# PEER feed-forward: 24 tokens instead of 16 handled by row gathers, with the dot, gather and round schedules and the SBUF sizes resized to match

A Trainium2 kernel in raw Bass, reviewed for correctness before it was run.

## The reference

~~~python
import math
import jax, jax.numpy as jnp
from jax import lax
import numpy as np
D_MODEL = 1024
BATCH = 1
SEQ = 256
DEPTH = 1
GRID_W = 64
N_DIFF_HEADS = 4
DIFF_HEAD_DIM = 64
DIFF_V_DIM = 2 * DIFF_HEAD_DIM
ROPE_THETA = 500000.0
ROPE_DIM = DIFF_HEAD_DIM // 4
Q_BLOCK = 128
N_NA_HEADS = 8
NA_HEAD_DIM = 64
NA_KR_MAX = 8
NA_KC = 16
A_QK_W = N_DIFF_HEADS * 2 * DIFF_HEAD_DIM
A_V_W = N_DIFF_HEADS * DIFF_V_DIM
B_W = N_NA_HEADS * NA_HEAD_DIM
IN_W = 2 * A_QK_W + A_V_W + 3 * B_W + 2 * D_MODEL
PEER_HEADS = 8
PEER_N_KEYS = 128
PEER_N_EXPERTS = PEER_N_KEYS * PEER_N_KEYS
PEER_QUERY_DIM = 256
PEER_TOPK = 16
PEER_TOKEN_BLOCK = 128
EPS = 1e-6
kernel_name = "hybrid_diffattn_natten_peer_block"
def rmsnorm(x, g):
    xf = x.astype(jnp.float32)
    y = xf * lax.rsqrt(jnp.mean(xf * xf, axis=-1, keepdims=True) + EPS)
    return (y * g.astype(jnp.float32)).astype(x.dtype)
def rope_tables(seq_len):
    inv_freq = ROPE_THETA ** (-jnp.arange(0, ROPE_DIM, 2, dtype=jnp.float32) / ROPE_DIM)
    ang = jnp.arange(seq_len, dtype=jnp.float32)[:, None] * inv_freq[None, :]
    return jnp.cos(ang), jnp.sin(ang)
def apply_partial_rope(x, cos, sin):
    xr, xp = x[..., :ROPE_DIM], x[..., ROPE_DIM:]
    half = ROPE_DIM // 2
    x1, x2 = xr[..., :half], xr[..., half:]
    c, s = cos.astype(x.dtype), sin.astype(x.dtype)
    rot = jnp.concatenate([x1 * c - x2 * s, x2 * c + x1 * s], axis=-1)
    return jnp.concatenate([rot, xp], axis=-1)
def differential_attention(q, k, v, lam, lam_init, subln_g):
    B, S, _ = v.shape
    H, d = N_DIFF_HEADS, DIFF_HEAD_DIM
    q = q.reshape(B, S, H, 2, d).transpose(0, 2, 3, 1, 4)
    k = k.reshape(B, S, H, 2, d).transpose(0, 2, 3, 1, 4)
    v = v.reshape(B, S, H, DIFF_V_DIM).transpose(0, 2, 1, 3)
    cos, sin = rope_tables(S)
    q = apply_partial_rope(q, cos, sin) * (d ** -0.5)
    k = apply_partial_rope(k, cos, sin)
    n_blocks = S // Q_BLOCK
    qb = q.reshape(B, H, 2, n_blocks, Q_BLOCK, d).transpose(3, 0, 1, 2, 4, 5)
    lam_v = lam.astype(v.dtype)
    def block(q_blk):
        s = jnp.einsum('bhmqd,bhmkd->bhmqk', q_blk, k).astype(jnp.float32)
        p = jax.nn.softmax(s, axis=-1).astype(v.dtype)
        a = p[:, :, 0] - lam_v * p[:, :, 1]
        return jnp.einsum('bhqk,bhkv->bhqv', a, v)
    o = lax.map(block, qb)
    o = o.transpose(1, 0, 3, 2, 4).reshape(B, S, H, DIFF_V_DIM)
    o = rmsnorm(o, subln_g) * (1.0 - lam_init)
    return o.reshape(B, S, H * DIFF_V_DIM)
def neighbourhood_attention(q, k, v, rpb):
    B, S, _ = q.shape
    H, d = N_NA_HEADS, NA_HEAD_DIM
    rows = S // GRID_W
    kr = min(NA_KR_MAX, rows)
    def to_grid(t):
        return t.reshape(B, rows, GRID_W, H, d).transpose(0, 3, 1, 2, 4)
    qg = to_grid(q) * (d ** -0.5)
    kg, vg = to_grid(k), to_grid(v)
    cols = jnp.arange(GRID_W)
    col_start = jnp.clip(cols - NA_KC // 2, 0, GRID_W - NA_KC)
    col_idx = col_start[:, None] + jnp.arange(NA_KC)[None, :]
    col_bias_idx = col_idx - cols[:, None] + (NA_KC - 1)
    def row_block(r):
        rs = jnp.clip(r - kr // 2, 0, rows - kr)
        k_rows = lax.dynamic_slice_in_dim(kg, rs, kr, axis=2)
        v_rows = lax.dynamic_slice_in_dim(vg, rs, kr, axis=2)
        k_nb = k_rows[:, :, :, col_idx, :]
        v_nb = v_rows[:, :, :, col_idx, :]
        q_r = lax.dynamic_index_in_dim(qg, r, axis=2, keepdims=False)
        row_bias_idx = rs + jnp.arange(kr) - r + (NA_KR_MAX - 1)
        bias = rpb[:, row_bias_idx[:, None, None], col_bias_idx[None, :, :]]
        bias = bias.transpose(0, 2, 1, 3)
        s = jnp.einsum('bhcd,bhicjd->bhcij', q_r, k_nb) + bias[None]
        s = s.astype(jnp.float32).reshape(B, H, GRID_W, kr * NA_KC)
        p = jax.nn.softmax(s, axis=-1).astype(v.dtype).reshape(B, H, GRID_W, kr, NA_KC)
        return jnp.einsum('bhcij,bhicjd->bhcd', p, v_nb)
    o = lax.map(row_block, jnp.arange(rows))
    return o.transpose(1, 0, 3, 2, 4).reshape(B, S, H * d)
def peer_ffn(x, w_query, sub_keys, expert_u, expert_v):
    B, S, D = x.shape
    TB, PH, K = PEER_TOKEN_BLOCK, PEER_HEADS, PEER_TOPK
    xt = x.reshape(B * S // TB, TB, D)
    def block(xb):
        q = (xb @ w_query).reshape(TB, PH, 2, PEER_QUERY_DIM // 2)
        s = jnp.einsum('thpd,hpkd->thpk', q, sub_keys).astype(jnp.float32)
        v_half, i_half = lax.top_k(s, K)
        cand = v_half[:, :, 0, :, None] + v_half[:, :, 1, None, :]
        cidx = i_half[:, :, 0, :, None] * PEER_N_KEYS + i_half[:, :, 1, None, :]
        top_s, pos = lax.top_k(cand.reshape(TB, PH, K * K), K)
        idx = jnp.take_along_axis(cidx.reshape(TB, PH, K * K), pos, axis=-1)
        g = jax.nn.softmax(top_s, axis=-1).astype(xb.dtype)
        u = expert_u[idx]
        a = jax.nn.gelu(jnp.einsum('td,thkd->thk', xb, u), approximate=False)
        return jnp.einsum('thk,thkd->td', g * a, expert_v[idx])
    return lax.map(block, xt).reshape(B, S, D)
def setup_inputs(seed: int = 0) -> dict:
    key = jax.random.key(seed)
    ks = jax.random.split(key, 20)
    f32 = jnp.float32
    nrm = lambda k, shape, scale: jax.random.normal(k, shape, f32) * scale
    return {
        "x": nrm(ks[0], (BATCH, SEQ, D_MODEL), 1.0),
        "w_in": nrm(ks[1], (DEPTH, D_MODEL, IN_W), D_MODEL ** -0.5),
        "w_proj_a": nrm(ks[2], (DEPTH, A_V_W, D_MODEL), A_V_W ** -0.5),
        "w_proj_b": nrm(ks[3], (DEPTH, B_W, D_MODEL), B_W ** -0.5),
        "w_out": nrm(ks[4], (DEPTH, D_MODEL, D_MODEL), D_MODEL ** -0.5),
        "norm_mix": 1.0 + nrm(ks[5], (DEPTH, D_MODEL), 0.02),
        "norm_ffn": 1.0 + nrm(ks[6], (DEPTH, D_MODEL), 0.02),
        "norm_final": 1.0 + nrm(ks[7], (D_MODEL,), 0.02),
        "lambda_q1": nrm(ks[8], (DEPTH, DIFF_HEAD_DIM), 0.1),
        "lambda_k1": nrm(ks[9], (DEPTH, DIFF_HEAD_DIM), 0.1),
        "lambda_q2": nrm(ks[10], (DEPTH, DIFF_HEAD_DIM), 0.1),
        "lambda_k2": nrm(ks[11], (DEPTH, DIFF_HEAD_DIM), 0.1),
        "diff_subln": 1.0 + nrm(ks[12], (DEPTH, DIFF_V_DIM), 0.02),
        "na_rpb": nrm(ks[13], (DEPTH, N_NA_HEADS, 2 * NA_KR_MAX - 1, 2 * NA_KC - 1), 0.1),
        "peer_w_query": nrm(ks[14], (DEPTH, D_MODEL, PEER_HEADS * PEER_QUERY_DIM), D_MODEL ** -0.5),
        "peer_sub_keys": nrm(ks[15], (DEPTH, PEER_HEADS, 2, PEER_N_KEYS, PEER_QUERY_DIM // 2), (PEER_QUERY_DIM // 2) ** -0.5),
        "peer_u": nrm(ks[16], (DEPTH, PEER_N_EXPERTS, D_MODEL), D_MODEL ** -0.5),
        "peer_v": nrm(ks[17], (DEPTH, PEER_N_EXPERTS, D_MODEL), 0.5),
    }
def reference(x, w_in, w_proj_a, w_proj_b, w_out, norm_mix, norm_ffn, norm_final,
              lambda_q1, lambda_k1, lambda_q2, lambda_k2, diff_subln, na_rpb,
              peer_w_query, peer_sub_keys, peer_u, peer_v):
    split_points = list(np.cumsum([A_QK_W, A_QK_W, A_V_W, B_W, B_W, B_W, D_MODEL])[:])
    h = x
    for l in range(DEPTH):
        lam_init = 0.8 - 0.6 * math.exp(-0.3 * l)
        lam = (jnp.exp(jnp.sum(lambda_q1[l].astype(jnp.float32) * lambda_k1[l].astype(jnp.float32)))
               - jnp.exp(jnp.sum(lambda_q2[l].astype(jnp.float32) * lambda_k2[l].astype(jnp.float32)))
               + lam_init)
        n = rmsnorm(h, norm_mix[l])
        proj = n @ w_in[l]
        qa, ka, va, qb, kb, vb, ga, gb = jnp.split(proj, split_points, axis=-1)
        y_a = differential_attention(qa, ka, va, lam, lam_init, diff_subln[l])
        y_b = neighbourhood_attention(qb, kb, vb, na_rpb[l])
        merged = (jax.nn.sigmoid(ga) * (y_a @ w_proj_a[l])
                  + jax.nn.sigmoid(gb) * (y_b @ w_proj_b[l]))
        h = h + merged @ w_out[l]
        h = h + peer_ffn(rmsnorm(h, norm_ffn[l]), peer_w_query[l], peer_sub_keys[l],
                         peer_u[l], peer_v[l])
    return rmsnorm(h, norm_final)
_drawn_inputs = setup_inputs
def setup_inputs(seed=0):
    import zlib
    import numpy as np
    out = dict(_drawn_inputs(seed))
    spreads = {}
    factors = {'norm_final': 2.866, 'lambda_k1': 4.413, 'lambda_q2': 4.713}
    for name, (base, spread) in spreads.items():
        noise = np.random.default_rng([zlib.crc32(name.encode()), seed]).standard_normal(out[name].shape)
        drawn = base * np.exp(spread * noise) if base else spread * noise
        out[name] = __import__('jax').numpy.asarray(drawn.astype(out[name].dtype))
    for name, factor in factors.items():
        out[name] = (out[name] * factor).astype(out[name].dtype)
    return out
~~~

## The kernel before

This version passed the check below.

Parts that the change does not touch are left out, as marked.

~~~python
from contextlib import ExitStack
import numpy as np
import concourse.bass as bass
from concourse import mybir
F32 = mybir.dt.float32
F32R = mybir.dt.float32r
U32 = mybir.dt.uint32
ALU = mybir.AluOpType
ACT = mybir.ActivationFunctionType
AX_X = mybir.AxisListType.X
P = 128
T = 256
TB = T // P
D = 1024
C = D // P
DH = 64
HA = 4
HB = 8
GRID_W, KC, KR_MAX = 64, 16, 8
ROWS = T // GRID_W
PH, NK, TOPK = 8, 128, 16
HP = PH * 2
EPS = 1e-6
LAM_INIT = 0.8 - 0.6 * float(np.exp(-0.0))
SCALE = DH ** -0.5
SINK = -3.0e38
MASKED = -1.0e30
T_QA, T_KA, T_VA = 0, HA, 2 * HA
T_QB = 3 * HA
T_KB, T_VB = T_QB + 4, T_QB + 8
T_GATE = T_QB + 12
T_PROJ = T_GATE + 16
T_OUT = T_PROJ + C
T_QUERY = T_OUT + C
T_U = T_QUERY + HP
NE_TILES = NK
T_V = T_U + NE_TILES
T_END = T_V + NE_TILES
RAW = 4
RING = 4
STORE_LAG = 5
LEAD = 3
UNROLL = 8
BY_BLOCK = 3
UNITS_A, UNITS_B = 8, 8
SLOT_A, SLOT_B = T_QB, T_GATE + 1
DVE_FRONT = (1, T_QUERY + 3)
ROPE_AT = {5: (0, 0), 6: (0, 1), 9: (1, 0), 10: (1, 1)}
BIAS_PARTS = 8
HALF_ROT = DH // 8
ROTATED = [(d + HALF_ROT) % (2 * HALF_ROT) if d < 2 * HALF_ROT else d for d in range(32)]
WARM = 12
N_COL = 2 * C + 1
WHOLE_LAG = 2
HALF = C // 2
RCOL_AT = 6
Y_AT = {T_GATE + 1: 0, T_GATE + 2: 1}
GTOK = 4
GSUB = 2
G_STEPS = (P - 16) // GTOK
G_FIRST = 41
G_LAST = G_FIRST + (G_STEPS - 1) // 3 * 8 + (G_STEPS - 1) % 3 * 3
ZERO_PARTS = 32
ZERO_COLS = NK * NK // ZERO_PARTS
HOTS = 4
DVE_LO = 16
EXP_AT = (11, 26)
TURN_AT = 39
LO_LEAD = 2
SCAN_LAG = 6
TINY = 1.0e-30
SHORT_X, SHORT_Y = 4, 4
N_CAND = SHORT_X * TOPK + (TOPK - SHORT_X) * SHORT_Y
APART = 16
NU = T - APART
GROUPS = 4
PER_GROUP = APART // GROUPS
DOTS_U = 12
RANKS_U = DOTS_U // GROUPS
DOT_TILES_U = (49, 55, 65, 68, 79, 84, 92, 97, 105, 111, 119, 124)
XROW_AT = 6
U_BUFS, V_BUFS = 4, 4
DOT_TILES = (10, 22, 38, 50)
DOT_GROUPS = (4, 7, 11, 14)
GELU_GROUPS = (2, 16)
SHARE_GROUPS = (3, 17)
ROW_TILES = (2, 9, 16, 23, 33, 39, 45, 51, 57, 63, 69, 75, 81, 87, 93, 99)
ROUND_TILES = (32, 56, 80, 104)
H_GROUP = 15
TAKE_GROUP = 28
PICK_TILE = 120
WIDE = 6
SLOT = P // GROUPS
def dot_at(i):
    return DOT_TILES_U.index(i) if i in DOT_TILES_U else None
def row_token(m):
    return m % GROUPS * PER_GROUP + m // GROUPS
def g_step_at(i):
    at = i - G_FIRST
    if at < 0 or at % 8 not in (0, 3, 6):
        return None
    k = at // 8 * 3 + at % 8 // 3
    return k if k < G_STEPS else None
CONST = {}
_at = 0
for _name, _n in (("ident", P), ("cos", T), ("sin", T), ("iota16", 16), ("mask", GRID_W), ("part", 1)):
    CONST[_name] = (_at, _at + _n)
    _at += _n
N_CONST = _at
def unit_slot(n):
    return SLOT_A + n if n < UNITS_A else SLOT_B + n - UNITS_A
def units_at(slot, lag):
    return [n for n in range(UNITS_A + UNITS_B) if unit_slot(n) + lag == slot]
def token_pair(t):
    return T_VA <= t < T_QB or T_VB <= t < T_GATE
def bank_of(t):
    return (t // 2) % 2 if token_pair(t) else t % 2
def last_use(t):
    return max((x for x in range(t) if bank_of(x) == bank_of(t)), default=None)
def evac_engine(t):
    dve = lambda x: T_QB <= x < T_VB or T_GATE <= x < T_QUERY
    same = [x for x in range(t + 1) if dve(x) == dve(t)]
    return dve(t), len(same)
def act_takings(t):
    return sum(not evac_engine(x)[0] for x in range(t))
def build(nc, stream, urows, vrows, const, keys, bias, lamv, gfin, h1_dram, x_dram, a_dram, g_dram, out):
    with ExitStack() as top:
        def psum(name, shape):
            return top.enter_context(nc.psum_tensor(name, shape, F32))
        def sem(name):
            return top.enter_context(nc.semaphore(name))
        def sbs(stack, name, shape, dt=F32):
            return stack.enter_context(nc.sbuf_tensor(name, shape, dt))
        raw = [sbs(top, f"raw{s}", [P, C, P]) for s in range(RAW)]
        whis = sbs(top, "whis", [P, RING, C, P], F32R)
        wlos = sbs(top, "wlos", [P, RING, C, P], F32R)
        whi = [whis[:, s] for s in range(RING)]
        wlo = [wlos[:, s] for s in range(RING)]
        with ExitStack() as front:
            cst = sbs(front, "cst", [P, N_CONST])
            xcol = sbs(front, "xcol", [P, N_COL + C * T])
            col = xcol[:, 0:N_COL]
            xT = xcol[:, N_COL:N_COL + C * T].rearrange("p (c t) -> p c t", t=T)
            rstd = sbs(front, "rstd", [P, T])
            ones = sbs(front, "ones", [P, P])
            nmx = sbs(front, "nmx", [P, 16, 2])
            zs = sbs(front, "zs", [P, 16, 2])
            rz = sbs(front, "rz", [P, 16, 2])
            lam = sbs(front, "lam", [P, 8])
            rcol = sbs(front, "rcol", [P, TB])
            ssA = sbs(front, "ssA", [P, 2, TB * HA])
            with ExitStack() as mixer:
                qkT = sbs(mixer, "qkT", [P, 16, T])
                gates = sbs(mixer, "gates", [P, 16, T])
                vtok = sbs(mixer, "vtok", [P, TB, 8, P])
                biasm = sbs(mixer, "biasm", [P, TB, HB, T])
                prob = sbs(mixer, "prob", [P, 2, 2, T])
                dif = sbs(mixer, "dif", [P, 2, T])
                probT = sbs(mixer, "probT", [P, 2, 2 * T])
                rtmp = sbs(mixer, "rtmp", [P, 2, T])
                oA = sbs(mixer, "oA", [P, TB, HA, P])
                oB = sbs(mixer, "oB", [P, TB, HA, P])
                yf = sbs(mixer, "yf", [P, HA, P])
                mtmp = sbs(mixer, "mtmp", [P, 2, T])
                mfull = sbs(mixer, "mfull", [P, 2, T])
                mhi = sbs(mixer, "mhi", [P, C, T], F32R)
                mlo = sbs(mixer, "mlo", [P, C, T], F32R)
                yhi = sbs(mixer, "yhi", [P, C, T], F32R)
                ylo = sbs(mixer, "ylo", [P, C, T], F32R)
            with ExitStack() as router:
                qp = sbs(router, "qp", [P, HP, T])
                qpad = sbs(router, "qpad", [P, 16, T])
                keysT = sbs(router, "keysT", [P, HP, NK])
                sc = sbs(router, "sc", [P, TB, HP, NK])
                scm = sbs(router, "scm", [P, TB, NK])
                top_v = sbs(router, "top_v", [P, TB, HP, TOPK])
                top_i = sbs(router, "top_i", [P, TB, HP, TOPK], U32)
                tpad = sbs(router, "tpad", [P, TB, HP, TOPK])
                cand = sbs(router, "cand", [P, TB, PH, N_CAND])
                candm = sbs(router, "candm", [P, TB, N_CAND])
                pick_v = sbs(router, "pick_v", [P, TB, PH, TOPK])
                pick_p = sbs(router, "pick_p", [P, 3, TB, PH, TOPK], U32)
                pick_f = sbs(router, "pick_f", [P, TB, PH, TOPK])
                ppad = sbs(router, "ppad", [P, 2, TB, PH, TOPK])
                pick_x = sbs(router, "pick_x", [P, 2, TB, PH, TOPK])
                gdiv = sbs(router, "gdiv", [P, P])
                gtmp = sbs(router, "gtmp", [P, PH * TOPK])
                eq = sbs(router, "eq", [P, PH * TOPK, TOPK])
                route = sbs(router, "route", [P, TB, 3, PH, TOPK])
                gsum = sbs(router, "gsum", [P, 2, TB, PH])
        G = sbs(top, "G", [P, NU - P, NK])
        held = sbs(top, "held", [P, 117, NK])
        vpair = sbs(top, "vpair", [P, RING, 2, NU], F32R)
        small = sbs(top, "small", [P, T - P - 122, NK])
        hot_more = sbs(top, "hot_more", [P, GSUB, P], F32R)
        ghot_more = sbs(top, "ghot_more", [P, GSUB, 2, P], F32R)
        def piece(at, n):
            return held[:, at:at + n, :].rearrange("p a b -> p (a b)")
        gring = [held[:, s, :] for s in range(4)]
        aring = [piece(4 + 2 * s, 2)[:, 0:NU] for s in range(4)]
        wfull = [piece(12 + 2 * s, 2)[:, 0:NU] for s in range(2)]
        urow = [piece(16 + 8 * s, 8) for s in range(U_BUFS + V_BUFS)]
        xrow = [piece(80 + 8 * s, 8) for s in range(4)]
        ysum = xrow[0][:, 0:512]
        shares = piece(112, 5)[:, 0:SLOT // 2 + APART * SLOT]
        shares_at = shares[:, SLOT // 2:].rearrange("p (j n) -> p j n", j=GROUPS)[:, :, 0:(PER_GROUP - 1) * (SLOT + 1) + 1:SLOT + 1]
        gpair = [vpair[:, s] for s in range(RING)]
        glo = [vpair[:, s, 0, :] for s in range(RING)]
        ghi = [vpair[:, s, 1, :] for s in range(RING)]
        uoff = small[:, 2, 0:APART].bitcast(U32)
        share1 = small[:, 2, APART:2 * APART]
        dots = small[:, 2, 2 * APART:3 * APART]
        chosen = [small[:, 3, q * APART:(q + 1) * APART] for q in range(2)]
        ident2 = small[:, 4, :]
        goff = small[:, 0, :].bitcast(U32)
        gval = small[:, 1, :].rearrange("p (h k) -> p h k", h=PH)
        fin = sbs(top, "fin", [P, 12])
        iota = sbs(top, "iota", [P, P])[:]
        with ExitStack() as uphase:
            xhi = sbs(uphase, "xhi", [P, C, T], F32R)
            xlo = sbs(uphase, "xlo", [P, C, T], F32R)
            routeT = sbs(uphase, "routeT", [P, 3, P])
            ghiT = sbs(uphase, "ghiT", [P, P], F32R)
            hot1 = sbs(uphase, "hot1", [P, HOTS - 1, GSUB, P], F32R)
            ghot = sbs(uphase, "ghot", [P, HOTS - 1, GSUB, 2, P], F32R)
            ast = [sbs(uphase, f"ast{s}", [P, T]) for s in range(2)]
        with ExitStack() as vphase:
            hT = sbs(vphase, "hT", [P, C, T])
            sq = sbs(vphase, "sq", [P, C, T])
            hg = sbs(vphase, "hg", [P, C, T])
            again = sbs(vphase, "again", [P, 1])
            epsc = sbs(vphase, "epsc", [P, 1])
            gfc = sbs(vphase, "gfc", [P, C])
        result = hT[:].rearrange("p (b x) t -> p b (x t)", b=TB)
        xtok = qpad[0:APART, 4:8, :].rearrange("p a t -> p (a t)")
        hots = [hot1[:, u] for u in range(HOTS - 1)] + [hot_more[:]]
        ghots = [ghot[:, u] for u in range(HOTS - 1)] + [ghot_more[:]]
        zeros = ghot[:].rearrange("p u t h i -> p (u t h i)").bitcast(F32)[:, 0:ZERO_COLS]
        g_parts = g_dram.rearrange("(n p f) o -> n p (f o)", p=P, f=ZERO_COLS)
        g_tiles = g_dram.rearrange("(n p f) o -> n p (f o)", p=P, f=P)
        picked = vrows.rearrange("n p c m -> (n p) (c m)")
        def K(name):
            a, b = CONST[name]
            return cst[:, a:b]
        ident = K("ident")
        pOO = psum("pOO", [P, 2, 512])
        pO = [pOO[:, 0, :], pOO[:, 1, :]]
        pSS = psum("pSS", [P, 2, 512])
        pS = [pSS[:, 0, :], pSS[:, 1, :]]
        pTT = psum("pTT", [P, 2, 512])
        pT = [pTT[:, 0, :], pTT[:, 1, :]]
        pG = [pSS, pTT]
        pMM = psum("pMM", [P, 2, 512])
        pM = [pMM[:, 0, :], pMM[:, 1, :]]
        wide_pairs = [pTT, pMM, pOO]
        wide = [wide_pairs[c // 2][:, c % 2, 0:2 * NU].rearrange("p (q n) -> p q n", q=2) for c in range(WIDE)]
        acc = [wide_pairs[c // 2][:, c % 2, NU:NU + T] for c in range(WIDE)] + [pS[1][:, q * T:(q + 1) * T] for q in range(2)]
        end7 = pM[1][:, 0:NU]
        ends = [[pSS[:, q, :] for q in range(2)], [pTT[:, q, :] for q in range(2)]]
        sums = [pO[0][:, 0:1], pM[0][:, 0:1]]
        raw_landed = [sem(f"raw_landed{s}") for s in range(RAW)]
        head_landed = sem("head_landed")
        second_hi = sem("second_hi")
        head_hi = sem("head_hi")
        head_lo = sem("head_lo")
        x_landed = [sem(f"x_landed{q}") for q in range(4)]
        const_landed = sem("const_landed")
        ones_ready = sem("ones_ready")
        squares_dve = sem("squares_dve")
        squares_added = sem("squares_added")
        bias_landed = sem("bias_landed")
        keys_landed = sem("keys_landed")
        hi_ready = sem("hi_ready")
        lo_ready = sem("lo_ready")
        tile_done = sem("tile_done")
        evac_act = sem("evac_act")
        evac_dve = sem("evac_dve")
        dve_order = sem("dve_order")
        squares = sem("squares")
        ssq_done = sem("ssq_done")
        meansq = sem("meansq")
        root = sem("root")
        normed = sem("normed")
        rstd_ready = sem("rstd_ready")
        rstd_turned = sem("rstd_turned")
        rcol_ready = sem("rcol_ready")
        gated = sem("gated")
        norm_hi = sem("norm_hi")
        norm_lo = sem("norm_lo")
        lam_sums = sem("lam_sums")
        lam_exps = sem("lam_exps")
        gain_hi = sem("gain_hi")
        gain_lo = sem("gain_lo")
        roped = sem("roped")
        bias_masked = sem("bias_masked")
        scores_done = sem("scores_done")
        scores_taken = sem("scores_taken")
        max_ready = sem("max_ready")
        exp_done = sem("exp_done")
        dif_ready = sem("dif_ready")
        probs_turned = sem("probs_turned")
        turned_taken = sem("turned_taken")
        pv_done = sem("pv_done")
        pv_taken = sem("pv_taken")
        ya_meansq = sem("ya_meansq")
# ... lines 306 to 369 left out
        out_stored = sem("out_stored")
        block = top.enter_context(nc.Block())
        @block.sync
        def _(sp):
# ... lines 374 to 424 left out
                j = dot_at(t - T_U + XROW_AT)
                if j is not None:
                    if j == 0:
                        sp.wait_ge(xtok_stored, 16)
                        sp.wait_ge(gbanks_free, 2)
                    load_xrow(j)
            for s in range(RAW):
                load(T_V + s, s, vrows[s:s + 1])
                i = NE_TILES + s - STORE_LAG
                store(i, i % 2)
                if s == 1:
                    for q in range(4):
                        sp.wait_ge(a_stored[q % 2], 16 * (q // 2 + 1))
                        sp.dma_start(aring[q], a_dram[q]).then_inc(a_landed[q], 16)
            def load_v(i, s):
                row = vrows[i] if isinstance(i, int) else vrows[bass.ds(i, 1)]
                sp.wait_ge(lo_ready, i + (T_V - RAW + 1))
                sp.dma_start(raw[s][:], row).then_inc(raw_landed[s], 16)
            def load_a(i, s):
                sp.wait_ge(w_ready, i - 3)
                sp.dma_start(aring[s], a_dram[bass.ds(i, 1)] if not isinstance(i, int) else a_dram[i]).then_inc(a_landed[s], 16)
                sp.dma_start(gring[s], g_tiles[bass.ds(i, 1)] if not isinstance(i, int) else g_tiles[i]).then_inc(g_landed[s], 16)
            for s in range(RAW):
                load_v(RAW + s, s)
                i = NE_TILES + RAW + s - STORE_LAG
                if i < NE_TILES:
                    store(i, i % 2)
                sp.wait_ge(a_stored[s % 2], 16 * ((RAW + s) // 2 + 1))
                load_a(RAW + s, s)
            for s in range(2):
                sp.wait_ge(a_stored[s], 16 * (NE_TILES // 2))
            def groups(first, end):
                with sp.Fori(first, end) as g:
                    for s in range(RAW):
                        load_v(g * RAW + s, s)
                        load_a(g * RAW + s, s)
            first = 2
            for j, end in enumerate(DOT_GROUPS):
                groups(first, end + 1)
                load_xrow(DOTS_U + j)
                first = end + 1
                if end == H_GROUP - 1:
                    sp.wait_ge(tile_done, T_V)
                    sp.wait_ge(g_done, 2 * G_STEPS)
                    sp.wait_ge(h1_stored, 16)
                    sp.dma_start(gfc[:], gfin).then_inc(final_landed, 16)
                    sp.dma_start(hT[:, 0:HALF, :], h1_dram[:, 0:HALF, :]).then_inc(final_landed, 16)
            groups(first, TAKE_GROUP)
            sp.dma_start(hT[:, HALF:C, :], h1_dram[:, HALF:C, :]).then_inc(final_landed, 16)
            groups(TAKE_GROUP, NE_TILES // RAW)
            for b in range(TB):
                if b < TB - 1:
                    sp.wait_ge(act_rows, b + 1)
                    sp.dma_start(out[:, b, 0:512], result[:, b, 0:512]).then_inc(out_stored, 16)
                sp.wait_ge(out_ready, b + 1)
                sp.dma_start(out[:, b, 512:D], result[:, b, 512:D]).then_inc(out_stored, 16)
            sp.wait_ge(out_stored, 16 * 2 * TB)
        @block.gpsimd
        def _(pool):
            pool.memset(ones[:], 1.0).then_inc(ones_ready, 1)
            pool.memset(zeros, 0.0).then_inc(zeros_ready, 1)
            def low(t, s):
                pool.wait_ge(hi_ready, t)
                pool.tensor_tensor(wlo[s], raw[s][:], whi[s].bitcast(F32), ALU.subtract).then_inc(lo_ready, 1)
            pool.wait_ge(lo_ready, DVE_FRONT[1])
            for t in range(DVE_FRONT[1], T_U + DVE_LO):
                low(t, t % RING)
            def gather_u(j):
                if j >= U_BUFS:
                    pool.wait_ge(dots_done, j - U_BUFS + 1)
                s = row_token(j)
                pool.indirect_dma_start(urow[j % U_BUFS], None, urows, bass.IndirectOffsetOnAxis(uoff[:, s:s + 1], 0)).then_inc(urow_landed[j % U_BUFS], 16)
            def gather_v(m):
                r = m // GROUPS
                if r:
                    pool.wait_ge(rounds_done, r)
                s = row_token(m)
                pool.indirect_dma_start(urow[U_BUFS + m % V_BUFS], None, picked, bass.IndirectOffsetOnAxis(uoff[:, s:s + 1], 0)).then_inc(urow_landed[U_BUFS + m % V_BUFS], 16)
            pool.wait_ge(g_zeroed, 16 * ZERO_PARTS)
            pool.wait_ge(offsets_ready, 1)
            pool.wait_ge(gates_ready, 1)
            for h in range(PH):
                if h == 2:
                    pool.wait_ge(uoff_ready, 1)
                    pool.wait_ge(gbanks_free, 2)
                if h >= 2:
                    gather_u(2 * (h - 2))
                    gather_u(2 * (h - 2) + 1)
                if h:
                    pool.wait_ge(g_scattered, 16 * TOPK * h)
                for k in range(TOPK):
                    n = h * TOPK + k
                    if h == 0:
                        pool.indirect_dma_start(g_dram, bass.IndirectOffsetOnAxis(goff[:, n:n + 1], 0), gval[:, h, k:k + 1], None).then_inc(g_scattered, 16)
                    else:
                        pool.indirect_dma_start(g_dram, bass.IndirectOffsetOnAxis(goff[:, n:n + 1], 0), gval[:, h, k:k + 1], None,
                                                compute_op=ALU.add).then_inc(g_scattered, 16)
            pool.wait_ge(g_scattered, 16 * PH * TOPK)
            for q in range(4):
                pool.dma_start(gring[q], g_tiles[q]).then_inc(g_first[q], 16)
            for i in range(ROW_TILES[-1] + 1):
                if i in DOT_TILES:
                    pool.wait_ge(tile_done, T_V + i)
                    gather_u(DOTS_U + DOT_TILES.index(i))
                if i in ROW_TILES:
                    pool.wait_ge(tile_done, T_V + i)
                    gather_v(ROW_TILES.index(i))
            pool.wait_ge(sq_done, 2)
            pool.tensor_tensor(sq[:, 2, :], sq[:, 2, :], sq[:, 3, :], ALU.add).then_inc(sq_folded, 1)
            pool.wait_ge(sq_paired, 1)
            pool.wait_ge(sq_folded, 1)
            pool.tensor_tensor(sq[:, 0, :], sq[:, 0, :], sq[:, 2, :], ALU.add).then_inc(sq_folded, 1)
        @block.scalar
        def _(act):
            def hi(t, s, turn):
                act.wait_ge(raw_landed[s], turn * 16)
                if not (isinstance(t, int) and t < RING):
                    act.wait_ge(tile_done, t - RING + 1)
                act.activation(whi[s], raw[s][:], ACT.Copy).then_inc(hi_ready, 1)
            def landings(t):
                return t // RAW + 1
            def hi_at(t):
                if t < T_END:
                    hi(t, t % RING, landings(t))
            def gained_hi(gain0, c):
                act.activation((yhi if gain0 else xhi)[:, c, :], xT[:, c, :], ACT.Copy, scale=col[:, gain0 + c:gain0 + c + 1]).then_inc(gain_hi, 1)
            def rms_root(k):
                act.wait_ge(meansq, k)
                act.activation(rstd[:], rstd[:], ACT.Sqrt).then_inc(root, 1)
            def normed_hi(c):
                act.wait_ge(normed, c + 1)
                act.activation(xhi[:, c, :], gates[:, c, :], ACT.Copy).then_inc(norm_hi, 1)
            def tanh_gate(j):
                act.wait_ge(evac_dve, evac_engine(T_GATE + j)[1])
                act.activation(gates[:, j, :], gates[:, j, :], ACT.Tanh, scale=0.5).then_inc(gated, 1)
            for q in range(2):
                at = slice(N_COL + 2 * q * T if q else 0, N_COL + (2 * q + 2) * T)
                act.dma_start(xcol[:, at], const["xcol"][:, at]).then_inc(x_landed[q], 16)
            act.preload_act_table(ACT.Sqrt)
            for c in range(C):
                act.wait_ge(x_landed[c // 2], 16)
                gained_hi(0, c)
            def raw_copy(k):
                act.wait_ge(tile_done, k + 1)
                act.activation(qkT[:, k, :], pO[k % 2][:, 0:T], ACT.Copy, scale=SCALE if k < HA else 1.0).then_inc(evac_act, 1)
            for half in range(2):
                part = slice(half * HALF, (half + 1) * HALF)
                act.wait_ge(raw_landed[1], 16)
                act.activation(whi[1][:, part], raw[1][:, part], ACT.Copy).then_inc(hi_ready if half else second_hi, 1)
            hi_at(2)
            raw_copy(0)
            act.activation(gates[:, 0:C // 2, :], xT[:, 0:C // 2, :], ACT.Square).then_inc(squares, 1)
            hi_at(3)
            for k in range(T_PROJ):
                if 0 < k < T_VA:
                    raw_copy(k)
                if k:
                    hi_at(k + LEAD)
                if k < T_VA:
                    if k == 3:
                        rms_root(1)
                        act.wait_ge(lam_sums, 1)
                        act.activation(lam[:, 2:4], lam[:, 0:2], ACT.Exp).then_inc(lam_exps, 1)
                elif token_pair(k) and k % 2:
                    act.wait_ge(tile_done, k + 1)
                    if k == T_VA + 1:
                        act.wait_ge(rcol_ready, 1)
                    v = k - 1 - T_VA if k < T_QB else k - 1 - T_VB + HA
                    for b in range(TB):
                        last = act.activation(vtok[:, b, v:v + 2, :], pO[bank_of(k)][:, b * 2 * P:(b + 1) * 2 * P].rearrange("p (v n) -> p v n", v=2),
                                              ACT.Copy, scale=rcol[:, b:b + 1])
                    last.then_inc(evac_act, 2)
                if k > T_GATE:
                    tanh_gate(k - 1 - T_GATE)
                for n in units_at(k - 1, 3):
                    if n < UNITS_A:
                        act.wait_ge(pv_done, n + 1)
                        act.activation(gates[:, n // 2, n % 2 * P:(n % 2 + 1) * P], pM[n % 2][:, 0:P], ACT.Square, accum_out=ssA[:, 1, n:n + 1])
                        act.activation(oA[:, n // HA, n % HA, :], pM[n % 2][:, 0:P], ACT.Copy).then_inc(pv_taken, 1)
                    else:
                        act.wait_ge(pv_done, n + 1)
                        act.activation(yhi[:, HA + (n - UNITS_A) % HA, (n - UNITS_A) // HA * P:((n - UNITS_A) // HA + 1) * P], pM[n % 2][:, 0:P], ACT.Copy).then_inc(yb_hi, 1)
                for n in units_at(k, 1):
                    if n >= UNITS_A:
                        act.wait_ge(inverse_ready, n - UNITS_A + 1)
                        for m in range(2):
                            act.activation(prob[:, n % 2, m, :], prob[:, n % 2, m, :], ACT.Copy, scale=rz[:, n, m:m + 1]).then_inc(prob_normed, 1)
                for n in units_at(k, 0):
                    act.wait_ge(max_ready, n + 1)
                    if n >= 2:
                        if n - 2 < UNITS_A:
                            act.wait_ge(dif_ready, n - 1)
                        else:
                            act.wait_ge(probs_turned, n - 1)
                    for m in range(2):
                        src = pS[m][:, 0:T] if n < UNITS_A else prob[:, n % 2, m, :]
                        act.activation(prob[:, n % 2, m, :], src, ACT.Exp, bias=nmx[:, n, m:m + 1],
                                       accum_out=zs[:, n, m:m + 1]).then_inc(exp_done, 1)
                if k == T_GATE - 1:
                    act.wait_ge(ya_meansq, 1)
                    act.activation(ssA[:, 0, :], ssA[:, 0, :], ACT.Sqrt).then_inc(ya_root, 1)
# ... lines 626 to 643 left out
            def take_scores(hp):
# ... lines 645 to 647 left out
                for b in range(TB):
                    last = act.activation(sc[:, b, hp, :], pS[hp % 2][:, b * NK:(b + 1) * NK], ACT.Copy, scale=rcol[:, b:b + 1])
                last.then_inc(sbank_taken, 1)
            for k in range(T_QUERY, T_U):
# ... lines 652 to 661 left out
                if j == C + 3:
                    act.wait_ge(norm_lo, C)
                    act.wait_ge(xtok_turned, 1)
                    act.activation(xtok.rearrange("p (b n) -> p b n", b=2), pTT[0:APART], ACT.Copy).then_inc(xtok_ready, 1)
            act.preload_act_table(ACT.Gelu)
            def gelu(i):
# ... lines 668 to 679 left out
            def u_tile(i):
# ... lines 681 to 696 left out
                if k is not None:
                    if k == 0:
                        act.wait_ge(h1_stored, 16)
                    act.wait_ge(g_done, k * 2 + 2)
                    act.activation(G[:, k * GTOK:(k + 1) * GTOK, :],
                                   pG[k % 2][:].rearrange("p b (t h i) -> p (b t) h i", t=GSUB, h=2)[:, :, 0], ACT.Copy).then_inc(g_copied, 1)
                if ahead is not None:
# ... lines 704 to 718 left out
            def gelu_dots(part):
                act.wait_ge(dots_done, APART if part else DOTS_U)
                at = slice(DOTS_U, APART) if part else slice(0, DOTS_U)
                act.activation(dots[:, at], dots[:, at], ACT.Gelu).then_inc(dots_gelu, 1)
            groups(1, GELU_GROUPS[0])
# ... lines 724 to 759 left out
        def _(dve):
# ... lines 761 to 1013 left out
            for q in range(2):
                dve.tensor_copy(chosen[q].rearrange("p (j q) -> p j q", j=GROUPS), ident.rearrange("p (j n) -> p j n", j=GROUPS)[:, :, q * SLOT // 2:q * SLOT // 2 + PER_GROUP])
            dve.tensor_copy(steps16, K("iota16"))
            for b in range(TB):
# ... lines 1018 to 1065 left out
                if b == 0:
                    flat = [route[:, 0, q].rearrange("p h k -> p (h k)") for q in range(2)]
                    link(dve.tensor_scalar(bases, flat[1], float(P), K("part"), ALU.mult, ALU.add))
                    dve.scalar_tensor_tensor(goff, flat[0], float(NK * P), bases, ALU.mult, ALU.add).then_inc(offsets_ready, 1)
                dve.wait_ge(pick_exp, b + 1)
                link(dve.tensor_reduce(gsum[:, 0, b], route[:, b, 2], AX_X, ALU.add))
# ... lines 1072 to 1079 left out
            link(dve.tensor_copy(routeT[:], pM[1][:, 0:3 * P].rearrange("p (a t) -> p a t", a=3)))
            dve.scalar_tensor_tensor(uoff, routeT[:, 0, P - APART:P], float(NK), routeT[:, 1, P - APART:P], ALU.mult, ALU.add).then_inc(uoff_ready, 1)
            link(dve.tensor_copy(share1, routeT[:, 2, P - APART:P]))
            whole, ratio = routeT[:, 2, :], gdiv[:]
            dve.tensor_copy(ghiT[:], whole).then_inc(gbanks_free, 1)
# ... lines 1085 to 1101 left out
            def add_low(k):
                dve.wait_ge(g_copied, k + 1)
                at = G[:, k * GTOK:(k + 1) * GTOK, :]
                dve.tensor_tensor(at, pG[k % 2][:].rearrange("p b (t h i) -> p (b t) h i", t=GSUB, h=2)[:, :, 1], at, ALU.add).then_inc(gbanks_free, 1)
            def dot(j):
# ... lines 1107 to 1109 left out
            def gates_apart(part):
                if part == 0:
                    link(dve.memset(shares, 0.0))
                dve.wait_ge(dots_gelu, part + 1)
                ranks = slice(RANKS_U, PER_GROUP) if part else slice(0, RANKS_U)
# ... lines 1115 to 1145 left out
            for i in range(G_FIRST, NE_TILES):
# ... lines 1147 to 1157 left out
                if i == G_LAST + 1:
                    dve.wait_ge(gbanks_free, 2 + G_STEPS)
                    dve.wait_ge(g_done, 2 * G_STEPS)
                if i == NE_TILES - 2:
                    weights(0, 0, 1)
# ... lines 1163 to 1174 left out
            first = SHARE_GROUPS[0]
            for j, end in enumerate(DOT_GROUPS):
                groups(first, end + 1)
                dot(DOTS_U + j)
                first = end + 1
            groups(first, SHARE_GROUPS[1])
# ... lines 1181 to 1224 left out
        def _(pe):
# ... lines 1226 to 1420 left out
            def score_keys(hp):
# ... lines 1422 to 1427 left out
                for b in range(TB):
                    last = pe.matmul(pS[hp % 2][:, b * NK:(b + 1) * NK], qp[:, hp, b * P:(b + 1) * P], keysT[:, hp, :], start=True, stop=True)
                last.then_inc(key_scores, 1)
            for k in range(T_QUERY, T_U):
# ... lines 1432 to 1446 left out
                if j == C + 2:
                    pe.wait_ge(normed, C)
                    for c in range(C):
                        last = pe.transpose(pT[c // 4][0:APART, c % 4 * P:(c % 4 + 1) * P], gates[:, c, NU:T], ident)
                    last.then_inc(xtok_turned, 1)
            pe.wait_ge(norm_lo, C)
# ... lines 1453 to 1466 left out
            for i in range(NE_TILES):
# ... lines 1468 to 1486 left out
                if i < 2:
                    score_keys(HP - 2 + i)
            pe.wait_ge(gbanks_free, 2 + G_STEPS)
            def v_products(i, s, c, closing=False, dst=None, opening=False):
                last = None
# ... lines 1492 to 1507 left out
            def rows_round(r):
                pe.wait_ge(shares_ready, 1 if r < RANKS_U else 2)
                last = None
                for half in range(2):
                    for j in range(GROUPS):
                        m = r * GROUPS + j
                        if half == 0:
                            pe.wait_ge(urow_landed[U_BUFS + m % V_BUFS], 16 * (r + 1))
                        at = row_token(m) * SLOT + (0 if half else SLOT // 2)
                        last = pe.matmul(pSS[j * SLOT:(j + 1) * SLOT, 0, :], shares[:, at:at + SLOT], urow[U_BUFS + m % V_BUFS][:, half * 512:(half + 1) * 512],
                                         start=r == 0 and half == 0, stop=r == PER_GROUP - 1 and half == 1)
                last.then_inc(rounds_done, 1)
# ... lines 1520 to 1527 left out
            first = UNROLL
            for r, end in enumerate(ROUND_TILES):
                with pe.Fori(first // UNROLL, end // UNROLL) as g:
                    for n in range(UNROLL):
# ... lines 1532 to 1604 left out
def kernel(x, w_in, w_proj_a, w_proj_b, w_out, norm_mix, norm_ffn, norm_final,
# ... lines 1606 to 1619 left out
    xcol = np.concatenate([cols, xT.reshape(P, C * T)], axis=1)
    keys = np.asarray(peer_sub_keys)[0].reshape(HP, NK, P).transpose(2, 0, 1)
    tok = np.arange(T)
    dr = tok[None, :] // GRID_W - tok[:, None] // GRID_W + KR_MAX - 1
# ... lines 1624 to 1629 left out
    for name, a in (("stream", stream), ("vrows", vrows), ("xcol", xcol), ("consts", constants()), ("count", count),
# ... lines 1631 to 1633 left out
        aps[name] = nc.dram_tensor(f"in_{name}", a.shape, mybir.dt.from_np(a.dtype), kind="ExternalInput").ap()
    h1_dram = nc.dram_tensor("h1_scratch", (P, C, T), F32).ap()
    x_dram = nc.dram_tensor("x_scratch", (APART, D), F32).ap()
    a_dram = nc.dram_tensor("a_scratch", (NE_TILES, P, NU), F32).ap()
    g_dram = nc.dram_tensor("g_scratch", (NK * NK * P, 1), F32).ap()
    out = nc.dram_tensor("out_0", (P, TB, D), F32, kind="ExternalOutput").ap()
# ... lines 1640 to 1645 left out
~~~

## The change

The change moves eight more tokens from the dense expert sweep to the row-gather path by raising `APART` from 16 to 24. The dense tiles then stream 232 columns, and two fewer G steps are needed. Sixteen of the 24 dot products run under the U sweep and eight under the V sweep, and the gathered V rows are reduced in six rounds of four. The schedule tuples are respaced, Pool issues four extra U-row gathers after the scatters, and `held` grows by two rows for the longer `shares` strip.

~~~diff
--- before.py
+++ after.py
@@ -56,9 +56,9 @@
 RCOL_AT = 6
 Y_AT = {T_GATE + 1: 0, T_GATE + 2: 1}
 GTOK = 4
 GSUB = 2
-G_STEPS = (P - 16) // GTOK
+G_STEPS = (P - 24) // GTOK
 G_FIRST = 41
 G_LAST = G_FIRST + (G_STEPS - 1) // 3 * 8 + (G_STEPS - 1) % 3 * 3
 ZERO_PARTS = 32
 ZERO_COLS = NK * NK // ZERO_PARTS
@@ -70,23 +70,23 @@
 SCAN_LAG = 6
 TINY = 1.0e-30
 SHORT_X, SHORT_Y = 4, 4
 N_CAND = SHORT_X * TOPK + (TOPK - SHORT_X) * SHORT_Y
-APART = 16
+APART = 24
 NU = T - APART
 GROUPS = 4
 PER_GROUP = APART // GROUPS
-DOTS_U = 12
+DOTS_U = 16
 RANKS_U = DOTS_U // GROUPS
-DOT_TILES_U = (49, 55, 65, 68, 79, 84, 92, 97, 105, 111, 119, 124)
+DOT_TILES_U = (49, 55, 65, 68, 79, 84, 92, 97, 104, 109, 112, 115, 118, 121, 124, 126)
 XROW_AT = 6
 U_BUFS, V_BUFS = 4, 4
-DOT_TILES = (10, 22, 38, 50)
-DOT_GROUPS = (4, 7, 11, 14)
+DOT_TILES = (5, 12, 18, 24, 32, 38, 44, 50)
+DOT_GROUPS = (3, 5, 6, 8, 10, 11, 13, 14)
 GELU_GROUPS = (2, 16)
 SHARE_GROUPS = (3, 17)
-ROW_TILES = (2, 9, 16, 23, 33, 39, 45, 51, 57, 63, 69, 75, 81, 87, 93, 99)
-ROUND_TILES = (32, 56, 80, 104)
+ROW_TILES = (2, 7, 11, 15, 25, 29, 33, 36, 41, 45, 48, 52, 57, 61, 65, 68, 73, 76, 80, 84, 89, 92, 95, 98)
+ROUND_TILES = (24, 40, 56, 72, 88, 104)
 H_GROUP = 15
 TAKE_GROUP = 28
 PICK_TILE = 120
 WIDE = 6
@@ -188,9 +188,9 @@
                 eq = sbs(router, "eq", [P, PH * TOPK, TOPK])
                 route = sbs(router, "route", [P, TB, 3, PH, TOPK])
                 gsum = sbs(router, "gsum", [P, 2, TB, PH])
         G = sbs(top, "G", [P, NU - P, NK])
-        held = sbs(top, "held", [P, 117, NK])
+        held = sbs(top, "held", [P, 119, NK])
         vpair = sbs(top, "vpair", [P, RING, 2, NU], F32R)
         small = sbs(top, "small", [P, T - P - 122, NK])
         hot_more = sbs(top, "hot_more", [P, GSUB, P], F32R)
         ghot_more = sbs(top, "ghot_more", [P, GSUB, 2, P], F32R)
@@ -201,9 +201,9 @@
         wfull = [piece(12 + 2 * s, 2)[:, 0:NU] for s in range(2)]
         urow = [piece(16 + 8 * s, 8) for s in range(U_BUFS + V_BUFS)]
         xrow = [piece(80 + 8 * s, 8) for s in range(4)]
         ysum = xrow[0][:, 0:512]
-        shares = piece(112, 5)[:, 0:SLOT // 2 + APART * SLOT]
+        shares = piece(112, 7)[:, 0:SLOT // 2 + APART * SLOT]
         shares_at = shares[:, SLOT // 2:].rearrange("p (j n) -> p j n", j=GROUPS)[:, :, 0:(PER_GROUP - 1) * (SLOT + 1) + 1:SLOT + 1]
         gpair = [vpair[:, s] for s in range(RING)]
         glo = [vpair[:, s, 0, :] for s in range(RING)]
         ghi = [vpair[:, s, 1, :] for s in range(RING)]
@@ -521,8 +521,10 @@
                                                 compute_op=ALU.add).then_inc(g_scattered, 16)
             pool.wait_ge(g_scattered, 16 * PH * TOPK)
             for q in range(4):
                 pool.dma_start(gring[q], g_tiles[q]).then_inc(g_first[q], 16)
+            for j in range(2 * (PH - 2), DOTS_U):
+                gather_u(j)
             for i in range(ROW_TILES[-1] + 1):
                 if i in DOT_TILES:
                     pool.wait_ge(tile_done, T_V + i)
                     gather_u(DOTS_U + DOT_TILES.index(i))
~~~

## The check

The check is the build for the chip, then a run in the instruction-level simulator with its race detector on. The run must end, and the outputs must be finite and agree with the reference within bounds. The ways it can end:

A. it passes
B. a data race: two accesses to the same memory (SBUF, PSUM or DRAM) that nothing orders, a PSUM bank conflict among them
C. a semaphore race: a wait that different increments can meet, or an increment or clear that is not ordered with a wait and can change what the wait sees
D. deadlock or hang: instructions wait on each other for ever, whether the build finds the cycle, the simulator stops, or the run times out
E. NaN or inf turns up in an output or on the way
F. wrong values: finite, but they differ from the reference by more than the check allows
G. a read of memory that was never written or still holds another tile's data, or an access out of bounds
H. the build refuses the kernel: no space, an operand or instruction that the hardware rules do not allow, or a check of the builder such as low-precision accumulation
I. the chip stops the program with an error

## The review, before the run

**Counts and waits.**
- `PER_GROUP`=6 and `RANKS_U`=4. `DOT_TILES_U` has 16 entries, `DOT_TILES` and `DOT_GROUPS` 8 each, `ROW_TILES` 24, and `ROUND_TILES` 6, all multiples of 8.
- The scatter loop issues `gather_u` 0..11. The new loop issues 12..15, and `DOT_TILES` issues 16..23, so every gather appears once.
- `gather_u(15)` waits for `dots_done` 12, which is the dot at tile 115. Pool waits on nothing that follows it, so there is no cycle.
- If the x-row ring of four waits as the U ring does, the load for dot 15 sits at tile 120 and needs dot 11 at tile 115. The DVE low split there needs about tile 117, already loaded.
- `G_STEPS`=26 and `G_LAST`=108. Every `2 + G_STEPS` wait follows the constant.
- `rows_round(4)`, after tile 88, needs the second share signal, due around group 17 (tile 68).

**Shapes.**
- `shares` needs 16+24·32=784 floats, and seven rows give 896. `held` ends at 112+7=119.
- `shares_at` takes 0:166:33 of 192, six ranks. Both window halves in `rows_round` select only their own token.
- `uoff`, `share1` and `dots` end at column 72 of 128.
- `wide` uses 464 columns and `acc` 232:488, inside a bank.

**SBUF addresses.** This place deserves the least trust. The kernel reuses memory by closing `ExitStack`s, so `G` starts where `front` started. Offsets below are floats per partition from that point.

- The `front` tensors take 721+2065+256+128+96+8+2+16 = 3292.
- `mixer` adds 29184 and ends at 32476. Its last tensor, `ylo`, covers 30428..32476.

The later `top` tensors must reach past 32476, because `xhi`, the first tensor of `uphase`, is live throughout the mixer. ACT fills it at the start through `gained_hi(0, c)`, and it feeds the w_in projections up to the last gate tile.

| | before | after |
|---|---|---|
| G | 14336 | 13312 |
| held | 14976 | 15232 |
| vpair | 1920 | 1856 |
| small, hot_more, ghot_more, fin, iota | 1676 | 1676 |
| `xhi` starts at | 32908 | 32076 |

Before, `xhi` cleared `ylo` by 432 floats. Now the last 400 floats of `ylo` lie on `xhi`. Chunk 6 columns 112.. and chunk 7 fall on `xhi[:, 0]` and the first 144 columns of `xhi[:, 1]`. Alignment padding of 32 or 64 bytes does not close a gap of that size. `iota`, formerly outside the mixer, now covers 31948..32076, inside `ylo` too.

**Are the two live together?** The B units run at `SLOT_B = T_GATE + 1` onward. ACT writes their high halves to `yhi[:, HA + (n - UNITS_A) % HA, ...]` four slots later, and the matching low halves belong in `ylo`. Unit n=10 has slot T_GATE+3, so its low half is written around T_GATE+7. Its columns 112..127 of chunk 6 land on `xhi[:, 0, 0:16]`. Units 11, 14 and 15 overwrite more.

PE still multiplies gate tiles up to T_GATE+15 by `xhi`. The low-half write is released by the unit's PV product and `yb_hi`. The following gate matmuls wait for weight splits and a free output bank. Nothing was written to order `ylo` against `xhi`, since they never shared bytes. The detector should see a write and PE reads with no ordering. On a chip, the gates would be computed from overwritten x.

**Capacity.** About 207 KB per partition after the change, under the roughly 208 KiB that the Trainium skill's SBUF page leaves usable, so the build should not refuse for space.

**Other reuse.** The U rows, x rows and `shares` move lower with `held`, the U rows and most of the x rows over router tensors. The gathers wait for `uoff_ready` and `gbanks_free`, which come after the routing. `small` now covers a sliver of `yhi` and part of `ylo`, but is filled in the routing stage.

Chances: A 12%, B 68%, C 2%, D 3%, E 1%, F 8%, G 4%, H 2%, I 0%.
Forecast: B

## The result

The version failed with a data race.

~~~text
RaceCondition: Single-core race (core 0)
WRITE(ylo) without proper synchronization with prior op READ(xhi) which is PE instruction #892, but this WRITE is only synchronized with PE instructions through #879.
Prior Instruction I-7911 :  PE Matmult out=[dt.float32@pOO_set:[[1024, 128], [1, 256]]] in=[dt.float32r@xhi_set:[[2048, 128], [1, 256]], dt.float32r@wlos_set:[[4096, 128], [1, 128]]] start_tensor_calc=False stop_tensor_calc=False tile_size=(128, 128) tile_position=(0, 0) 
Current Instruction I-4537 : DVE TensorTensor wait:S[yb_hi]>=3 out=[dt.float32r@ylo_set+1536:[[2048, 128], [1, 128]]] in=[dt.float32@pMM_set:[[1024, 128], [1, 128]], dt.float32@yhi_set+1536:[[2048, 128], [1, 128]]] op=AluOpType.subtract  update:S[yb_lo]++1
~~~

## The repair

A later version passed the same check. Against the failing version:

~~~diff
--- before.py
+++ after.py
@@ -183,19 +183,19 @@
                 pick_f = sbs(router, "pick_f", [P, TB, PH, TOPK])
                 ppad = sbs(router, "ppad", [P, 2, TB, PH, TOPK])
                 pick_x = sbs(router, "pick_x", [P, 2, TB, PH, TOPK])
                 gdiv = sbs(router, "gdiv", [P, P])
                 gtmp = sbs(router, "gtmp", [P, PH * TOPK])
                 eq = sbs(router, "eq", [P, PH * TOPK, TOPK])
                 route = sbs(router, "route", [P, TB, 3, PH, TOPK])
                 gsum = sbs(router, "gsum", [P, 2, TB, PH])
         G = sbs(top, "G", [P, NU - P, NK])
-        held = sbs(top, "held", [P, 119, NK])
+        held = sbs(top, "held", [P, 125, NK])
         vpair = sbs(top, "vpair", [P, RING, 2, NU], F32R)
         small = sbs(top, "small", [P, T - P - 122, NK])
         hot_more = sbs(top, "hot_more", [P, GSUB, P], F32R)
         ghot_more = sbs(top, "ghot_more", [P, GSUB, 2, P], F32R)
         def piece(at, n):
             return held[:, at:at + n, :].rearrange("p a b -> p (a b)")
         gring = [held[:, s, :] for s in range(4)]
         aring = [piece(4 + 2 * s, 2)[:, 0:NU] for s in range(4)]
         wfull = [piece(12 + 2 * s, 2)[:, 0:NU] for s in range(2)]
~~~

## Why

**The layout.** `raw`, `whis` and `wlos` stay on the `top` stack. `front`, with `mixer` and then `router` inside it, is closed before `G` is allocated, so `G` starts at the address where `front` started. In floats per partition from that point:

- The `front` tensors take 3292.
- `mixer` takes 29184 more. Its last tensor, `ylo`, lies at 30428..32476.
- `xhi` is the first tensor of `uphase`. It begins where `G`, `held`, `vpair`, `small`, `hot_more`, `ghot_more`, `fin` and `iota` end.

No printed line states that these tensors must together reach past 32476. The layout depends on it all the same, because `xhi` is already in use during the mixer: `gained_hi(0, c)` fills it at the start.

**What the change did.** `APART = 24` makes `NU` 232.

- `G = sbs(top, "G", [P, NU - P, NK])` falls from 14336 to 13312.
- `vpair` falls from 1920 to 1856.
- `held` at 119 rows grows by 256, enough for the longer `shares`.

The net change is −832. `xhi` moves from 32908, which cleared `ylo` by 432, to 32076, which is 400 floats inside it. Padding is not counted here, but the tool's message confirms that the two share bytes.

**How the message arises.**

- The write is to `ylo_set+1536`, 128 columns, with `wait:S[yb_hi]>=3`. 1536 is 6·256, so this is chunk 6, first token block: unit n = 10, the third B unit.
- The overlap starts at `ylo` offset 32076 − 30428 = 1648, which is chunk 6 column 112. The last 16 columns of the write are therefore `xhi[:, 0, 0:16]`.
- Units 8 and 9 write chunks 4 and 5, below the overlap, so unit 10 is the first that can collide.
- The read is a matmul on `xhi_set` with no offset and 256 columns, so it reads `xhi[:, 0, :]`. Its weights are `wlos` in ring slot 0.
- PE had done that read as instruction #892, while DVE was ordered behind PE only through #879. The waits on the `ylo` write cover that unit's own product and its high half, and the detector found none that covers the projection matmul.

**The repair.** Its one changed line makes `held` 125 rows. That adds 768 floats, so `xhi` starts at 32844, 368 past the end of `ylo`, and `iota` at 32716 is clear as well. No printed `piece` reaches past row 119, so the added rows are only padding.

This is a cure and not a silencing, since the two tensors no longer share bytes. It adds no wait and leaves the new schedules, `APART`, the gathers and the rounds as they were, so the passing run clears all of them. The total comes to about 210,224 bytes per partition, slightly less than before the change.

By the same arithmetic 123 rows would put `xhi` at 32588 and be the smallest number that clears `xhi`, though `iota` would then start at 32460 and still lie on the last 16 floats of `ylo` (not run). The condition remains unwritten, so another shrink of `G` that uses up the 368 floats could bring the fault back.

**Not settled.** The printed lines do not fix which tile instruction #892 belongs to. They also do not show whether `iota`, which lay inside `ylo` in the failing version, would have raced too.

## On a chip

It would do harm on a chip: the low halves of the neighbourhood-attention output land in bytes of `xhi`, so gate matmuls that run afterwards would multiply by the wrong operand and give finite wrong values. This was not run on a chip; it rests on the addresses derived from the code, and on gate tiles still reading `xhi` then, whose PE lines are left out. The Trainium skill's page "Trainium Architecture — The Big Picture" also says that engines run in parallel and that unsynchronised access to the same memory is a real hazard.

## The review in hindsight

The review was right in letter and cause. The deciding step was to stop at the shapes of neither `held` nor `shares` and to add up every allocation after `front` closes: "Before, `xhi` cleared `ylo` by 432 floats. Now the last 400 floats of `ylo` lie on `xhi`."

It then asked whether both are live at once and named the unit: "Its columns 112..127 of chunk 6 land on `xhi[:, 0, 0:16]`." The tool reported exactly that write, `ylo_set+1536` behind `yb_hi` at 3, against a PE read of `xhi` chunk 0.

The claim "Nothing was written to order `ylo` against `xhi`, since they never shared bytes" was an inference, as the DVE lines that write `ylo` are left out. The message's #892 against #879 bears it out.

## What to carry to other kernels

When memory is reused by closing scopes, resizing a tensor moves the tensors allocated after it while its scope is open, so recompute the start addresses and compare them with the end of each closed scope whose tensors are still live. A buffer that shrinks can be as dangerous as one that grows: here the build had room, and the fault was the lost distance between `xhi` and `ylo`. Waits written for tensors that never shared bytes may order nothing between them once they do. Where the layout needs such a distance, compute the padding from the sizes rather than relying on a row count that happens to suffice.
